# Expert-row gather moved from fp32 to split fp32r operands, with its buffers overlaid on mixer scratch and on the normalised rows

A Trainium2 kernel in raw Bass, reviewed for correctness before it was run.

## The reference

~~~python
import math
import jax, jax.numpy as jnp
from jax import lax
import numpy as np
D_MODEL = 1024
BATCH = 1
SEQ = 256
DEPTH = 1
BLOCK = 128
A_GROUPS = 4
A_GROUP_DIM = 128
A_WIDTH = A_GROUPS * A_GROUP_DIM
B_HEADS = 4
B_QK_DIM = 64
B_V_DIM = 2 * B_QK_DIM
B_QK_WIDTH = B_HEADS * 2 * B_QK_DIM
B_WIDTH = B_HEADS * B_V_DIM
C_HEADS = 8
C_HEAD_DIM = 64
C_WIDTH = C_HEADS * C_HEAD_DIM
N_BRANCHES = 3
GATE_WIDTH = N_BRANCHES * D_MODEL
IN_SPLITS = (A_WIDTH, A_WIDTH, B_QK_WIDTH, B_QK_WIDTH, B_WIDTH, C_WIDTH, C_WIDTH, C_WIDTH, GATE_WIDTH)
IN_WIDTH = 2 * A_WIDTH + 2 * B_QK_WIDTH + B_WIDTH + 3 * C_WIDTH + GATE_WIDTH
N_EXPERTS = 16
N_GROUPS = 4
EXPERTS_PER_GROUP = N_EXPERTS // N_GROUPS
TOP_K = 2
D_FF_EXPERT = 512
EPS = 1e-6
kernel_name = "hybrid_gated_gmlp_diffattn_stickbreak_groupmoe"
def rms_norm(x, g):
    xf = x.astype(jnp.float32)
    y = xf * lax.rsqrt(jnp.mean(xf * xf, axis=-1, keepdims=True) + EPS)
    return (y * g.astype(jnp.float32)).astype(x.dtype)
def alibi_slopes(n):
    start = 2.0 ** (-8.0 / n)
    return jnp.asarray([start ** (i + 1) for i in range(n)], dtype=jnp.float32)
def chunked_spatial_gating(u, v, w_s, b_s, g_v):
    bsz, seq, _ = u.shape
    u = jax.nn.gelu(u)
    v = rms_norm(jax.nn.gelu(v), g_v)
    vc = v.reshape(bsz, seq // BLOCK, BLOCK, A_GROUPS, A_GROUP_DIM)
    causal = jnp.tril(jnp.ones((BLOCK, BLOCK), dtype=bool))
    w = jnp.where(causal[None], w_s, 0).astype(v.dtype)
    mixed = jnp.einsum('gts,bcsgd->bctgd', w, vc) + b_s.T.astype(v.dtype)[None, None, :, :, None]
    return u * mixed.reshape(bsz, seq, A_WIDTH)
def diff_attention(q, k, v, lam, slopes):
    bsz, seq = q.shape[:2]
    nb = seq // BLOCK
    scale = B_QK_DIM ** -0.5
    qb = jnp.moveaxis(q.reshape(bsz, nb, BLOCK, B_HEADS, 2, B_QK_DIM), 1, 0)
    key_pos = jnp.arange(seq)
    def one_block(args):
        qblk, i = args
        q_pos = i * BLOCK + jnp.arange(BLOCK)
        dist = (q_pos[:, None] - key_pos[None, :]).astype(jnp.float32)
        s = jnp.einsum('bqhmd,bkhmd->bhmqk', qblk, k).astype(jnp.float32) * scale
        s = s - slopes[None, :, None, None, None] * dist
        s = jnp.where(dist >= 0, s, -jnp.inf)
        p = jax.nn.softmax(s, axis=-1)
        a = p[:, :, 0] - lam * p[:, :, 1]
        return jnp.einsum('bhqk,bkhe->bqhe', a.astype(v.dtype), v)
    out = lax.map(one_block, (qb, jnp.arange(nb)))
    return jnp.moveaxis(out, 0, 1).reshape(bsz, seq, B_HEADS, B_V_DIM)
def stick_breaking_attention(q, k, v):
    bsz, seq = q.shape[:2]
    nb = seq // BLOCK
    scale = C_HEAD_DIM ** -0.5
    qb = jnp.moveaxis(q.reshape(bsz, nb, BLOCK, C_HEADS, C_HEAD_DIM), 1, 0)
    key_pos = jnp.arange(seq)
    def one_block(args):
        qblk, i = args
        q_pos = i * BLOCK + jnp.arange(BLOCK)
        strict = q_pos[:, None] > key_pos[None, :]
        z = jnp.einsum('bqhd,bkhd->bhqk', qblk, k).astype(jnp.float32) * scale
        log_beta = jax.nn.log_sigmoid(z)
        log_keep = jnp.where(strict, log_beta - z, 0.0)
        after = lax.cumsum(log_keep, axis=3, reverse=True) - log_keep
        a = jnp.where(strict, jnp.exp(log_beta + after), 0.0)
        return jnp.einsum('bhqk,bkhd->bqhd', a.astype(v.dtype), v)
    out = lax.map(one_block, (qb, jnp.arange(nb)))
    return jnp.moveaxis(out, 0, 1).reshape(bsz, seq, C_WIDTH)
def hybrid_mixer(xn, w_in, w_s, b_s, g_v, diff_lambda, subln_g, w_up_a, w_up_b, w_up_c, w_out, lambda_init):
    bsz, seq, _ = xn.shape
    proj = xn @ w_in
    points, acc = [], 0
    for width in IN_SPLITS[:-1]:
        acc += width
        points.append(acc)
    ua, va, qb, kb, vb, qc, kc, vc, gl = jnp.split(proj, points, axis=-1)
    y_a = chunked_spatial_gating(ua, va, w_s, b_s, g_v)
    lamp = diff_lambda.astype(jnp.float32)
    lam = jnp.exp(jnp.sum(lamp[0] * lamp[1])) - jnp.exp(jnp.sum(lamp[2] * lamp[3])) + lambda_init
    o_b = diff_attention(qb.reshape(bsz, seq, B_HEADS, 2, B_QK_DIM),
                         kb.reshape(bsz, seq, B_HEADS, 2, B_QK_DIM),
                         vb.reshape(bsz, seq, B_HEADS, B_V_DIM),
                         lam, alibi_slopes(B_HEADS))
    y_b = (rms_norm(o_b, subln_g) * (1.0 - lambda_init)).reshape(bsz, seq, B_WIDTH)
    y_c = stick_breaking_attention(qc.reshape(bsz, seq, C_HEADS, C_HEAD_DIM),
                                   kc.reshape(bsz, seq, C_HEADS, C_HEAD_DIM),
                                   vc.reshape(bsz, seq, C_HEADS, C_HEAD_DIM))
    g = jax.nn.sigmoid(gl.reshape(bsz, seq, N_BRANCHES, D_MODEL))
    merged = g[:, :, 0] * (y_a @ w_up_a) + g[:, :, 1] * (y_b @ w_up_b) + g[:, :, 2] * (y_c @ w_up_c)
    return merged @ w_out
def grouped_moe(xn, router_w, router_bias, w1, w3, w2):
    bsz, seq, d = xn.shape
    xt = xn.reshape(-1, d)
    aff = jax.nn.sigmoid((xt @ router_w).astype(jnp.float32))
    sel = aff + router_bias.astype(jnp.float32)
    grouped = sel.reshape(-1, N_GROUPS, EXPERTS_PER_GROUP)
    group_score = lax.top_k(grouped, TOP_K)[0].sum(-1)
    best = jnp.argmax(group_score, axis=-1)
    cand = jnp.take_along_axis(grouped, best[:, None, None], axis=1)[:, 0]
    _, local = lax.top_k(cand, TOP_K)
    idx = best[:, None] * EXPERTS_PER_GROUP + local
    w = jnp.take_along_axis(aff, idx, axis=1)
    w = w / jnp.sum(w, axis=-1, keepdims=True)
    gate = jnp.sum(jax.nn.one_hot(idx, N_EXPERTS, dtype=jnp.float32) * w[..., None], axis=1)
    h = jax.nn.silu(jnp.einsum('td,edf->tef', xt, w1)) * jnp.einsum('td,edf->tef', xt, w3)
    h = h * gate[:, :, None].astype(h.dtype)
    y = jnp.einsum('tef,efd->td', h, w2)
    return y.reshape(bsz, seq, d)
def setup_inputs(seed: int = 0) -> dict:
    key = jax.random.key(seed)
    ks = jax.random.split(key, 20)
    f32 = jnp.float32
    resid = (2 * DEPTH) ** -0.5
    nrm = lambda k, shape, s: jax.random.normal(k, shape, dtype=f32) * s
    return {
        "x": nrm(ks[0], (BATCH, SEQ, D_MODEL), 1.0),
        "norm_mix_gain": 1.0 + nrm(ks[1], (DEPTH, D_MODEL), 0.02),
        "w_in": nrm(ks[2], (DEPTH, D_MODEL, IN_WIDTH), D_MODEL ** -0.5),
        "gmlp_w_s": nrm(ks[3], (DEPTH, A_GROUPS, BLOCK, BLOCK), BLOCK ** -0.5),
        "gmlp_b_s": 1.0 + nrm(ks[4], (DEPTH, A_GROUPS, BLOCK), 0.02),
        "gmlp_v_gain": 1.0 + nrm(ks[5], (DEPTH, A_WIDTH), 0.02),
        "diff_lambda": nrm(ks[6], (DEPTH, 4, B_QK_DIM), 0.1),
        "diff_subln_gain": 1.0 + nrm(ks[7], (DEPTH, B_V_DIM), 0.02),
        "w_up_a": nrm(ks[8], (DEPTH, A_WIDTH, D_MODEL), A_WIDTH ** -0.5),
        "w_up_b": nrm(ks[9], (DEPTH, B_WIDTH, D_MODEL), B_WIDTH ** -0.5),
        "w_up_c": nrm(ks[10], (DEPTH, C_WIDTH, D_MODEL), C_WIDTH ** -0.5),
        "w_out": nrm(ks[11], (DEPTH, D_MODEL, D_MODEL), D_MODEL ** -0.5 * resid),
        "norm_ffn_gain": 1.0 + nrm(ks[12], (DEPTH, D_MODEL), 0.02),
        "router_w": nrm(ks[13], (D_MODEL, N_EXPERTS), D_MODEL ** -0.5),
        "router_bias": nrm(ks[14], (N_EXPERTS,), 0.01),
        "moe_w1": nrm(ks[15], (DEPTH, N_EXPERTS, D_MODEL, D_FF_EXPERT), D_MODEL ** -0.5),
        "moe_w3": nrm(ks[16], (DEPTH, N_EXPERTS, D_MODEL, D_FF_EXPERT), D_MODEL ** -0.5),
        "moe_w2": nrm(ks[17], (DEPTH, N_EXPERTS, D_FF_EXPERT, D_MODEL), D_FF_EXPERT ** -0.5 * resid),
        "final_gain": 1.0 + nrm(ks[18], (D_MODEL,), 0.02),
    }
def reference(x, norm_mix_gain, w_in, gmlp_w_s, gmlp_b_s, gmlp_v_gain, diff_lambda, diff_subln_gain,
              w_up_a, w_up_b, w_up_c, w_out, norm_ffn_gain, router_w, router_bias,
              moe_w1, moe_w3, moe_w2, final_gain):
    for l in range(DEPTH):
        lambda_init = 0.8 - 0.6 * math.exp(-0.3 * l)
        h = x + hybrid_mixer(rms_norm(x, norm_mix_gain[l]), w_in[l], gmlp_w_s[l], gmlp_b_s[l], gmlp_v_gain[l],
                             diff_lambda[l], diff_subln_gain[l], w_up_a[l], w_up_b[l], w_up_c[l], w_out[l],
                             lambda_init)
        x = h + grouped_moe(rms_norm(h, norm_ffn_gain[l]), router_w, router_bias,
                            moe_w1[l], moe_w3[l], moe_w2[l])
    return rms_norm(x, final_gain)
_drawn_inputs = setup_inputs
def setup_inputs(seed=0):
    import zlib
    import numpy as np
    out = dict(_drawn_inputs(seed))
    spreads = {}
    factors = {'norm_mix_gain': 2.781,
     'gmlp_b_s': 19.294,
     'gmlp_v_gain': 27.903,
     'final_gain': 24.51,
     'diff_lambda': 5.671,
     'diff_subln_gain': 64.0,
     'norm_ffn_gain': 8.0,
     'router_bias': 4.012}
    for name, (base, spread) in spreads.items():
        noise = np.random.default_rng([zlib.crc32(name.encode()), seed]).standard_normal(out[name].shape)
        drawn = base * np.exp(spread * noise) if base else spread * noise
        out[name] = __import__('jax').numpy.asarray(drawn.astype(out[name].dtype))
    for name, factor in factors.items():
        out[name] = (out[name] * factor).astype(out[name].dtype)
    return out
~~~

## The kernel before

This version passed the check below.

Parts that the change does not touch are left out, as marked.

~~~python
from contextlib import ExitStack
import concourse.bass as bass
import concourse.mybir as mybir
F32 = mybir.dt.float32
F32R = mybir.dt.float32r
I32 = mybir.dt.int32
ALU = mybir.AluOpType
ACT = mybir.ActivationFunctionType
AX = mybir.AxisListType
P = 128
EPS = 1e-6
LAMBDA_INIT = 0.8 - 0.6
MASKED = -1e30
def trunk(nc, x, norm_mix_gain, w_in, gmlp_w_s, gmlp_b_s, gmlp_v_gain, diff_lambda, diff_subln_gain,
          w_up_a, w_up_b, w_up_c, w_out, norm_ffn_gain, router_w, router_bias,
          moe_w1, moe_w3, moe_w2, final_gain, out):
    T, D = x.shape[1], x.shape[2]
    TT, KD = T // P, D // P
    NG = gmlp_w_s.shape[1]
    AW = NG * P
    BH, BQ = 4, 64
    CH, CD = 8, 64
    E = router_w.shape[1]
    EG = 4
    NGR = E // EG
    F = moe_w1.shape[3]
    KF = F // P
    PAIRS = E // 2
    J = 64
    PASSES = PAIRS + 2 * T // J
    W3 = 3 * P
    B_SCALE, C_SCALE = BQ ** -0.5, CD ** -0.5
    SLOPES = [(2.0 ** (-8.0 / BH)) ** (i + 1) for i in range(BH)]
    RING, MIX_RING = 8, 4
    W1_SLOTS, W3_SLOTS, W2_SLOTS = ((4, 5), (1, 2)), (0, 3), (6, 7)
    CW = 512
    UA, VA, QB, KB, VB, QC, KC, VC = range(8)
    PROJ = [QB, KB, VB, QC, KC, VC, VA, UA]
    BRANCHES = [("B", 10, w_up_b), ("C", 12, w_up_c), ("A", 8, w_up_a)]
# ... lines 40 to 49 left out
    NC = len(chunks)
    split_order = [i for i in range(NC) if i not in up_chunk.values()]
    NH_IN = 2 * len([i for i in split_order if i < out_chunk])
    MASKS_AT = 4
    HALF = CW // 2
    NH = 2 * len(split_order)
    assert D // CW == 2 and F == CW and PAIRS % 2 == 0
    TIMELINE = [("proj", (0, 0)), ("proj", (0, 1)), ("proj", (1, 0)), ("proj", (1, 1)), ("ws_turn", 0),
# ... lines 58 to 79 left out
    with ExitStack() as ctx:
        def sb(name, shape, dt=F32):
            return ctx.enter_context(nc.sbuf_tensor(name, shape, dt))
        def sem(name):
            return ctx.enter_context(nc.semaphore(name))
        base = (nc.sbuf_base + 31) // 32 * 32
        ring_slab = sb("ring_slab", [P, RING * 4096 + 8192])
        SLOT = 4096 * 4
        def at(name, shape, offset, dt=F32R):
            return nc.alloc_sbuf_tensor_at(name, shape, dt, offset=base + offset)
        ring = at("ring", [P, RING, 4096], 0, F32)
        shared = MIX_RING * SLOT
        w_hi = [at(f"w_hi{b}", [P, KD, HALF], shared + b * SLOT // 2) for b in range(2)]
        w_lo = [at(f"w_lo{b}", [P, KD, HALF], shared + SLOT + b * SLOT // 2) for b in range(2)]
        x_hi = at("x_hi", [P, KD, T], shared + 2 * SLOT)
        x_lo = at("x_lo", [P, KD, T], shared + 2 * SLOT + SLOT // 2)
        b_bias = at("b_bias", [P, BH, W3], shared + 3 * SLOT, F32)
        o_b = at("o_b", [P, TT, BH, P], shared + 3 * SLOT + 4 * BH * W3, F32)
        prob = at("prob", [P, 4, W3], shared + 3 * SLOT + 4 * (BH * W3 + TT * BH * P), F32)
        WORK = RING * SLOT
        u_hi = [at("u_hi0", [P, 4, HALF], WORK + 4 * 1024), at("u_hi1", [P, 4, HALF], shared + 3 * SLOT)]
        u_lo = [at("u_lo0", [P, 4, HALF], WORK + 4 * 2048),
                at("u_lo1", [P, 4, HALF], shared + 3 * SLOT + 4 * BH * W3)]
        y_hi = {name: at("y_hi_" + name, [P, 4, T], WORK + 4 * o)
                for name, o in (("B", 4096), ("C", 5120), ("A", 6144))}
        y_lo = {name: at("y_lo_" + name, [P, 4, T], WORK + 4 * o)
                for name, o in (("B", 0), ("C", 3072), ("A", 7168))}
        merged_hi_parts = [at("merged_hi0", [P, 4, T], WORK),
                           at("merged_hi1", [P, 4, T], shared + 3 * SLOT + 4 * (BH * W3 + TT * BH * P))]
        merged_lo = at("merged_lo", [P, KD, T], WORK + 4 * 4096)
        ye_hi = at("ye_hi", [P, D], WORK + 4 * 2048)
        ye_lo = at("ye_lo", [P, D], WORK + 4 * 6144)
        selT = at("selT", [P, T], WORK + 4 * 4608)
        h_sb = sb("h_sb", [P, TT, D])
        xn = sb("xn", [P, TT, D])
        mergedT = xn[:, :, :].rearrange("p a (b t) -> p (a b) t", t=T)
        work = at("work", [P, 8192], WORK, F32)
        qbT = work[:, 0:1024].rearrange("p (h t) -> p h t", t=T)
        kbT = work[:, 1024:2048].rearrange("p (h t) -> p h t", t=T)
        vb = work[:, 2048:3072].rearrange("p (a n) -> p a n", a=TT)
        qcT = work[:, 3072:4096].rearrange("p (h t) -> p h t", t=T)
        kcT = work[:, 4096:5120].rearrange("p (h t) -> p h t", t=T)
        vc = work[:, 5120:6144].rearrange("p (a n) -> p a n", a=TT)
        va = work[:, 6144:7168].rearrange("p (a n) -> p a n", a=TT)
        uT = work[:, 7168:8192].rearrange("p (g t) -> p g t", t=T)
        yT = {"A": uT, "B": qbT, "C": qcT}
        hT = work[:, 6144:8192].rearrange("p (k t) -> p k t", t=T)
        xgT = work[:, 0:1024].rearrange("p (k j) -> p k j", j=2 * J)
        silu = work[:, 1024:1024 + F]
        he = work[:, 1536:1536 + F]
        heT = work[:, 3072:3584].rearrange("p (f j) -> p f j", j=2 * J)
        sel = work[:, 4096:4352]
        gated = work[:, 4352:4608]
        scratch = work[:, 3072:4096]
        def merged_hi(k):
            return merged_hi_parts[k // 4][:, k % 4, :]
        gain = sb("gain", [P, D])
        v_gain = sb("v_gain", [P, AW])
        sub_gain = sb("sub_gain", [P, 1])
        lam_in = sb("lam_in", [P, 4, BQ])
        b_row = sb("b_row", [1, NG * P])
        rw = sb("rw", [P, KD, E])
        ffn_gain = sb("ffn_gain", [P, KD])
        rbias = sb("rbias", [P, E])
        wsT = sb("wsT", [P, NG, P])
        ident = sb("ident", [P, P])
        ones = sb("ones", [P, P])
        from_here = sb("from_here", [P, P])
        before = sb("before", [P, P])
        c_mask = sb("c_mask", [P, W3])
        iota_i = sb("iota_i", [P, T + J], I32)
        iota = sb("iota", [P, T + J])
        diff = sb("diff", [P, 2, W3])
        diffT = sb("diffT", [P, 2, W3])
        dist = diffT[:, 0, :]
        dist_i = diffT[:, 1, :].bitcast(I32)
        ws = o_b[:, 0, :, :]
        gate = sb("gate", [P, 2, T])
        gated_up = sb("gated_up", [P, 2, T])
        st = sb("st", [P, 128])
        rt = work[:, 4864:4864 + 20 * TT * E].rearrange("p (r n) -> p r n", n=TT * E)
        tab = sb("tab", [P, 16])
        gate_col = sb("gate_col", [P, 1])
        PAIR, ODD, NTH, UP_TO, W1_FIRST = range(5)
        plan_f = sb("plan_f", [P, 5, PASSES + 1])
        plan = sb("plan", [1, 5, PASSES + 1], I32)
        sums = sb("sums", [P, 3, 2 * PAIRS])
        bank = ctx.enter_context(nc.psum_tensor("bank", [P, 8, 512], F32))
        PJ, UP, SC, TR, OV = 0, 2, 4, 6, 7
        slot_full = [sem(f"slot_full{s}") for s in range(RING)]
        w2_left = [sem(f"w2_left{e}") for e in range(2)]
        w3_top = [sem(f"w3_top{e}") for e in range(2)]
        ld_x = [sem(f"ld_x{a}") for a in range(TT)]
        ld_gain, ld_small, ld_ws, ld_ffn, ld_final, first_half = (
# ... lines 174 to 184 left out
        w_hi_ready, w_lo_ready = sem("w_hi_ready"), sem("w_lo_ready")
        u_hi_ready, u_lo_ready, y_split_done = sem("u_hi_ready"), sem("u_lo_ready"), sem("y_split_done")
        proj_done = sem("proj_done")
        pj_taken = [sem("pj_taken0"), sem("pj_taken1")]
        b_scored, b_max, b_exp, b_comb, b_diff, b_turned, b_turn_taken = (
            sem(n) for n in ("b_scored", "b_max", "b_exp", "b_comb", "b_diff", "b_turned", "b_turn_taken"))
        b_ov, b_ov_a, b_ov_d, b_normed, b_nturned, b_ready = (
            sem(n) for n in ("b_ov", "b_ov_a", "b_ov_d", "b_normed", "b_nturned", "b_ready"))
        c_scored, c_z, c_sp, c_summed, c_lo, c_prob, c_ov, c_ready = (
            sem(n) for n in ("c_scored", "c_z", "c_sp", "c_summed", "c_lo", "c_prob", "c_ov", "c_ready"))
        c_abs = sem("c_abs")
        a_gelu, a_vn, a_mixed, a_ready = (sem(n) for n in ("a_gelu", "a_vn", "a_mixed", "a_ready"))
        up_done, up_taken, merged, merged_split = (
            sem(n) for n in ("up_done", "up_taken", "merged", "merged_split"))
        out_done, h_ready, rows_ready = sem("out_done"), sem("h_ready"), sem("rows_ready")
        xn2_ready, turned2, turn2_a, turn2_d = (sem(n) for n in ("xn2_ready", "turned2", "turn2_a", "turn2_d"))
        nrs_ready, finished = sem("nrs_ready"), sem("finished")
        routed, aff_exp, masked, chosen_ready, pos_done, planned = (
            sem(n) for n in ("routed", "aff_exp", "masked", "chosen_ready", "pos_done", "planned"))
        stored = sem("stored")
        events = [sem(n) for n in ("sel", "gated", "gathered", "xg_a", "xg_d", "w1_done", "w3_done", "silu", "he",
                                   "he_turned", "heT", "gt_turned", "gt", "y_done", "ye_a", "ye_d")]
        (sel_ready, gated_ready, gathered, xg_a, xg_d, w1_done, w3_done, silu_ready, he_ready,
         he_turned, heT_ready, gt_turned, gt_ready, y_done, ye_a, ye_d) = events
        def full_at(i):
            return slot_full[i % MIX_RING], 16 * (i // MIX_RING + 1)
        def half_at(q):
            return full_at(split_order[q // 2]) if q else (first_half, 16)
        def half_read(q):
            n = q - 2 * len(PROJ)
            if q >= NH_IN:
# ... lines 216 to 223 left out
        def slot(i, k):
            return ring[:, i % MIX_RING, :].rearrange("p (k n) -> p k n", k=k)
        def u_quarter(r):
            return slot(up_chunk[BRANCHES[r // 4][0]], 4)[:, :, (r % 4) * HALF:(r % 4 + 1) * HALF]
        def before_experts(j):
            return len([i for i in range(NC) if i % MIX_RING == j]) if j < MIX_RING else 0
        SS, MS, RS, NRS = 0, 8, 16, 20
        LAMP, LAME, NLAM = 24, 26, 28
        NMAX, SUM, COEF = 32, 40, 48
        SSB, MSB, RSB = 56, 64, 72
        SSV, MSV, RSV = 80, 82, 84
        def col(c, n=1):
            return st[:, c:c + n]
        def out_view(q, a):
            return bank[:, 2 * q + a, 0:HALF]
        mix_scratch = diffT[:, :, :].rearrange("p m n -> p (m n)")[:, 0:AW]
        sub_gain_scaled = st[:, 90:91]
        def proj_dst(c, half):
            dst = {UA: uT, VA: va, QB: qbT, KB: kbT, VB: vb, QC: qcT, KC: kcT, VC: vc}[PROJ[c]]
            if PROJ[c] in (VA, VB, VC):
                return dst[:, :, half * HALF:(half + 1) * HALF]
            return dst[:, 2 * half:2 * half + 2, :]
        def bank_view(c, half):
            return bank[:, PJ + half, :].rearrange("p (h t) -> p h t", t=T)
        def all_passes(eng, expert_pass):
            eng.wait_ge(planned, 1)
            passes = eng.value_load(plan[0:1, UP_TO, PAIRS - 1:PAIRS], min_val=PAIRS, max_val=PASSES)
            with eng.Fori(0, passes) as n:
                expert_pass(n)
        def planned_value(eng, row, n, lo, hi):
            return eng.value_load(plan[0:1, row, bass.ds(n, 1)], min_val=lo, max_val=hi)
        block = ctx.enter_context(nc.Block())
        @block.sync
        def _(sp):
# ... lines 258 to 262 left out
            def expert_chunk(j, matrix, idx):
                sp.dma_start(ring[:, j, :].rearrange("p (k n) -> p k n", n=matrix.shape[3]),
                             matrix[0, idx].rearrange("(k p) n -> p k n", p=P)).then_inc(slot_full[j], 16)
            def w3_chunk(e, idx, b):
                ks = slice(b * KD // 2, (b + 1) * KD // 2)
                dst = ring[:, W3_SLOTS[e], :].rearrange("p (k n) -> p k n", n=F)[:, ks, :]
                sp.dma_start(dst, moe_w3[0, idx].rearrange("(k p) n -> p k n", p=P)[:, ks, :])\
                    .then_inc(slot_full[W3_SLOTS[e]] if b else w3_top[e], 16)
            def w2_chunk(e, idx, b):
                cols = slice(b * 512, (b + 1) * 512)
                dst = ring[:, W2_SLOTS[e], :].rearrange("p (k n) -> p k n", n=D)[:, :, cols]
                sp.dma_start(dst, moe_w2[0, idx].rearrange("(k p) n -> p k n", p=P)[:, :, cols])\
# ... lines 275 to 333 left out
            for a in range(TT):
                sp.wait_ge(rows_ready, a + 1)
                sp.dma_start(out[0, a * P:(a + 1) * P, :], xn[:, a, :]).then_inc(stored, 16)
            sp.wait_ge(stored, 16 * TT)
        @block.gpsimd
        def _(pool):
# ... lines 340 to 345 left out
            pool.iota(dist_i[:, 0:P], pattern=[[-1, P]], base=0, channel_multiplier=1).then_inc(pool_step, 1)
            pool.iota(dist_i[:, P:W3], pattern=[[-1, 2 * P]], base=P, channel_multiplier=1).then_inc(pool_step, 1)
            pool.iota(iota_i[:, :], pattern=[[1, T + J]], base=0, channel_multiplier=0).then_inc(pool_step, 1)
            pool.wait_ge(pool_step, 6)
# ... lines 350 to 380 left out
            for q in range(NH):
# ... lines 382 to 390 left out
                pool.tensor_tensor(w_lo[q % 2][:, :, :], w_half(q), w_hi[q % 2][:, :, :].bitcast(F32),
                                   ALU.subtract).then_inc(w_lo_ready, 1)
                r = q - 2 * len(PROJ)
                if 0 <= r < 4 * len(BRANCHES):
# ... lines 395 to 401 left out
                    pool.tensor_tensor(u_lo[r % 2][:, :, :], u_quarter(r), u_hi[r % 2][:, :, :].bitcast(F32),
                                       ALU.subtract).then_inc(u_lo_ready, 1)
            pool.wait_ge(ld_small, 16 * 7)
            pool.tensor_tensor(rw[:, :, :], rw[:, :, :], ffn_gain[:, :].unsqueeze(2).to_broadcast([P, KD, E]),
                               ALU.mult).then_inc(rw_scaled, 1)
            pool.wait_ge(xn2_ready, TT)
            pool.dma_start(gain[:, :], final_gain.partition_broadcast(P)).then_inc(ld_final, 16)
        @block.scalar
        def _(act):
# ... lines 411 to 424 left out
            for g in range(4):
                act.wait_ge(turned, g + 1)
                act.activation(x_hi[:, 2 * g:2 * g + 2, :], bank[:, SC + g, :].rearrange("p (k t) -> p k t", t=T),
                               ACT.Copy).then_inc(turn_taken_a, 1)
            act.preload_act_table_set("natural_log_exp_and_others")
            def proj(c, half):
                if half or PROJ[c] in (UA, VA):
                    return
                act.wait_ge(proj_done, 2 * c + 1)
                act.activation(proj_dst(c, half), bank_view(c, half), ACT.Copy).then_inc(pj_taken[0], 1)
            def b_scores(h):
                q = h % 2
# ... lines 437 to 445 left out
            def b_turn(h):
                act.wait_ge(b_turned, h + 1)
                if h >= 2:
                    act.wait_ge(b_ov, h - 1)
                act.activation(diffT[:, h % 2, :], bank[:, TR, 0:W3], ACT.Copy).then_inc(b_turn_taken, 1)
            def b_values(h):
                act.wait_ge(b_ov_d, h + 1)
# ... lines 453 to 479 left out
            def c_values(h):
                if h % 2:
                    act.wait_ge(c_ov, h + 1)
                    t = h // 2
                    act.activation(yT["C"][:, t, :], bank[:, OV, (t % 2) * T:(t % 2 + 1) * T],
                                   ACT.Copy).then_inc(c_ready, 1)
            def a_gelu_v(_):
                act.wait_ge(pj_taken[0], 7)
# ... lines 488 to 504 left out
            def gate_(b, d):
                n = KD * b + d
                act.wait_ge(proj_done, 16 + n + 1)
                if n >= 2:
                    act.wait_ge(up_taken, n - 1)
                act.activation(gate[:, n % 2, :], bank[:, PJ + n % 2, 0:T], ACT.Sigmoid)\
                   .then_inc(pj_taken[n % 2], 1)
            STEPS = {"proj": lambda i: proj(*i), "b_scores": b_scores, "b_turn": b_turn, "b_values": b_values,
                     "b_norm": b_norm, "b_done": b_done, "c_keep": c_keep, "c_logits": c_logits,
                     "c_values": c_values, "a_gelu_v": a_gelu_v, "a_norm": a_norm,
                     "a_gelu_u": a_gelu_u, "gate": lambda i: gate_(*i)}
            for step, i in TIMELINE:
                if step in STEPS:
                    STEPS[step](i)
            def turned_rows(a):
                act.wait_ge(turned2, 2 * a + 1)
                act.activation(hT[:, 0:4, a * P:(a + 1) * P], bank[:, SC + 2 * a, :].rearrange("p (k t) -> p k t", t=P),
                               ACT.Copy).then_inc(turn2_a, 1)
            act.preload_act_table_set("sqrt_and_others")
            act.wait_ge(merged, 2 * KD)
            for a in range(TT):
                act.wait_ge(h_ready, 7 + a)
                act.wait_ge(act_stat, 8 + a)
                square_sum(h_sb[:, a, :], col(SS + a), D)
                turned_rows(a)
            sqrt(col(RS, TT), col(MS, TT), 10)
            act.preload_act_table_set("natural_log_exp_and_others")
            act.wait_ge(routed, 1)
            act.wait_ge(nrs_ready, 1)
            for a in range(TT):
                act.activation(rt[:, 0, a * E:(a + 1) * E], bank[:, SC, a * E:(a + 1) * E], ACT.Exp,
                               scale=col(NRS + a)).then_inc(aff_exp, 1)
            def gathered_rows(n):
                act.wait_ge(gathered, 2 * n + 2)
                act.activation(xgT[:, 0:4, :], bank[:, 4, :].rearrange("p (k j) -> p k j", j=2 * J), ACT.Copy)\
                   .then_inc(xg_a, 1)
            def expert_pass(n):
                act.wait_ge(w1_done, n + 2)
                act.wait_ge(he_ready, n + 1)
                act.activation(silu, bank[:, 6, :], ACT.Silu).then_inc(silu_ready, 1)
                act.wait_ge(gt_turned, n + 2)
                act.activation(selT[:, :], bank[:, 4, 0:T], ACT.Copy)
                act.activation(gate_col[:, :], bank[:, 4, T:T + 1], ACT.Copy).then_inc(gt_ready, 1)
                act.wait_ge(he_turned, n + 2)
                act.activation(heT[:, :, :], bank[:, 6, :].rearrange("p (f j) -> p f j", j=2 * J),
                               ACT.Copy).then_inc(heT_ready, 1)
                gathered_rows(n + 1)
                for b in range(2):
                    act.wait_ge(y_done, 2 * n + 2 + b)
                    act.activation(ye_hi[:, b * 512:(b + 1) * 512], bank[:, 7 - b, :], ACT.Copy).then_inc(ye_a, 1)
            act.preload_act_table_set("silu_and_others")
            gathered_rows(0)
# ... lines 557 to 568 left out
        def _(dve):
# ... lines 570 to 577 left out
            def split(q):
# ... lines 579 to 584 left out
                if q == MASKS_AT:
                    dve.wait_ge(w_hi_ready, q + 1)
                    dve.wait_ge(w_lo_ready, q)
                    dve.tensor_tensor(w_lo[q % 2][:, :, :], w_half(q), w_hi[q % 2][:, :, :].bitcast(F32),
                                      ALU.subtract).then_inc(w_lo_ready, 1)
            dve.wait_ge(pool_step, 6)
            dve.tensor_copy(dist, dist_i).then_inc(consts_dve, 1)
# ... lines 592 to 603 left out
            for g in range(4):
                dve.wait_ge(turn_taken_a, g + 1)
                dve.tensor_tensor(x_lo[:, 2 * g:2 * g + 2, :],
                                  bank[:, SC + g, :].rearrange("p (k t) -> p k t", t=T),
                                  x_hi[:, 2 * g:2 * g + 2, :].bitcast(F32), ALU.subtract).then_inc(turn_taken_d, 1)
            split(1)
            def ws_turn(_):
# ... lines 611 to 633 left out
            def b_combine(h):
                q = h % 2
                if h == 0:
# ... lines 637 to 643 left out
                    dve.scalar_tensor_tensor(out=col(NLAM), in0=col(LAME + 1), scalar=-LAMBDA_INIT, in1=col(LAME),
                                             op0=ALU.add, op1=ALU.subtract).then_inc(consts_dve, 1)
                    dve.tensor_scalar(sub_gain_scaled, sub_gain[:, :], 1.0 - LAMBDA_INIT, None, ALU.mult)\
                       .then_inc(consts_dve, 1)
# ... lines 648 to 695 left out
            def c_logits(h):
                dve.wait_ge(c_summed, h + 1)
                dve.tensor_tensor(prob[:, h % 4, :], prob[:, h % 4, :], bank[:, UP + h % 2, 0:W3],
                                  ALU.subtract).then_inc(c_lo, 1)
            def a_norm(_):
                dve.wait_ge(act_stat, 7)
# ... lines 702 to 725 left out
            def y_split(b):
# ... lines 727 to 736 left out
                dve.tensor_tensor(y_lo[name][:, :, :], yT[name][:, :, :], y_hi[name][:, :, :].bitcast(F32),
                                  ALU.subtract).then_inc(y_split_done, 1)
                if b == 0:
                    u_split(0)
                    u_split(1)
            def gate_(b, d):
# ... lines 743 to 760 left out
                if b == 2:
# ... lines 762 to 764 left out
                    dve.tensor_tensor(merged_lo[:, d, :], mergedT[:, d, :], merged_hi(d).bitcast(F32),
                                      ALU.subtract).then_inc(merged_split, 1)
            STEPS = {"proj": lambda i: proj(*i), "ws_turn": ws_turn, "b_scores": b_scores,
                     "b_combine": b_combine, "b_values": b_values,
# ... lines 769 to 791 left out
            for a in range(TT):
                dve.scalar_tensor_tensor(out=xn[:, a, :], in0=h_sb[:, a, :], scalar=col(RS + a),
                                         in1=gain[:, :], op0=ALU.mult, op1=ALU.mult).then_inc(xn2_ready, 1)
            n_step = [0]
            def step(ins):
# ... lines 797 to 811 left out
            NGT = TT * NGR
# ... lines 813 to 830 left out
            def first_of_max(oh, v, n, w, m):
                def view(ap):
                    return ap.rearrange("p (a e) -> p a e", e=n)
                def wide(ap):
                    return ap.unsqueeze(2).to_broadcast([P, TT, n])
                step(dve.tensor_reduce(m, view(v), AX.X, ALU.max))
                tt(view(w), view(v), wide(m), ALU.is_equal)
                tt(view(w), view(w), tab[:, 0:n].unsqueeze(1).to_broadcast([P, TT, n]), ALU.mult)
                step(dve.tensor_reduce(m, view(w), AX.X, ALU.max))
                tt(view(oh), view(w), wide(m), ALU.is_equal)
            first_of_max(small(10, NGT), small(9, NGT), NGR, small(11, NGT), small(12, TT))
            ts(small(11, NGT), small(10, NGT), -MASKED, MASKED, ALU.mult, ALU.add)
            tt(by_group(r(2)), by_group(r(2)), small(11, NGT).unsqueeze(2).to_broadcast([P, NGT, EG]), ALU.add)
            first_of_max(r(13), r(2), E, r(14), small(12, TT))
            step(dve.scalar_tensor_tensor(out=r(2), in0=r(13), scalar=2 * MASKED, in1=r(2),
# ... lines 846 to 851 left out
            step(dve.reciprocal(small(16, TT), small(12, TT)))
            pair_order = "p (a q e) -> p a q e"
            dst17 = rt[:, 17, :].rearrange("p (q a e) -> p a q e", a=TT, e=2)
            dst18 = rt[:, 18, :].rearrange("p (q a e) -> p a q e", a=TT, e=2)
            for a in range(TT):
                ts(dst17[:, a], r(14).rearrange(pair_order, a=TT, e=2)[:, a], rt[:, 16, a:a + 1], None, ALU.mult)
            dve.wait_ge(pos_done, 1)
            tt(r(19), bank[:, SC, 0:TT * E], r(13), ALU.mult)
            for a in range(TT):
                step(dve.scalar_tensor_tensor(out=dst18[:, a], in0=r(19).rearrange(pair_order, a=TT, e=2)[:, a],
                                              scalar=-1.0, in1=r(13).rearrange(pair_order, a=TT, e=2)[:, a],
                                              op0=ALU.add, op1=ALU.add))
            def pick(row, pair):
                cols = slice(0, 4) if pair is None else bass.ds(pair * 4, 4)
                return rt[:, row, cols].unsqueeze(2).to_broadcast([P, 4, J])
            sel4 = sel.rearrange("p (a j) -> p a j", j=J)
            gated4 = gated.rearrange("p (a j) -> p a j", j=J)
            def select(pair, nth):
                cols = iota[:, 0:J] if nth is None else iota[:, bass.ds(nth * J, J)]
                dve.tensor_tensor(sel4, cols.unsqueeze(1).to_broadcast([P, 4, J]), pick(18, pair), ALU.is_equal)\
                   .then_inc(sel_ready, 1)
            def gate_rows(pair, m):
                dve.wait_ge(sel_ready, m + 2)
                dve.tensor_tensor(gated4, sel4, pick(17, pair), ALU.mult).then_inc(gated_ready, 1)
            def gathered_rows(n):
                dve.wait_ge(gathered, 2 * n + 3)
                dve.tensor_copy(xgT[:, 4:8, :], bank[:, 5, :].rearrange("p (k j) -> p k j", j=2 * J))\
                   .then_inc(xg_d, 1)
            most = tab[:, 0:PAIRS]
            step(dve.tensor_reduce(most, bank[:, SC + 1, 0:E].rearrange("p (q e) -> p q e", e=2), AX.X, ALU.max))
            select(None, None)
            gate_rows(None, 0)
            NP = PASSES + 1
            full = work[:, 5504:5504 + 3 * PAIRS].rearrange("p (q c) -> p q c", c=3)
            over = work[:, 5536:5536 + NP * PAIRS].rearrange("p (n q) -> p n q", q=PAIRS)
            weighed = work[:, 5536 + NP * PAIRS:5536 + 2 * NP * PAIRS].rearrange("p (n q) -> p n q", q=PAIRS)
            tt(full, most.unsqueeze(2).to_broadcast([P, PAIRS, 3]),
               iota[:, J:T:J].unsqueeze(1).to_broadcast([P, PAIRS, 3]), ALU.is_gt)
            extra = sums[:, 0, PAIRS:2 * PAIRS]
            step(dve.tensor_reduce(extra, full, AX.X, ALU.add))
# ... lines 892 to 899 left out
            tt(up_to, up_to, iota[:, 1:1 + PAIRS], ALU.add)
            tt(over, iota[:, 0:NP].unsqueeze(2).to_broadcast([P, NP, PAIRS]),
               up_to.unsqueeze(1).to_broadcast([P, NP, PAIRS]), ALU.is_ge)
            pair_row, odd_row, nth_row = (plan_f[:, i, :] for i in (PAIR, ODD, NTH))
            dve.tensor_reduce(pair_row, over, AX.X, ALU.add).then_inc(masked, 1)
# ... lines 905 to 909 left out
            tt(nth_row, nth_row, pair_row, ALU.add)
            dve.tensor_tensor(nth_row, iota[:, 0:NP], nth_row, ALU.subtract).then_inc(masked, 1)
            n_step[0] += 1
            dve.scalar_tensor_tensor(out=odd_row, in0=odd_row, scalar=-2.0, in1=pair_row,
# ... lines 914 to 918 left out
            def expert_pass(n):
# ... lines 920 to 930 left out
                for b in range(2):
                    dve.wait_ge(ye_a, 2 * n + 2 + b)
                    cols = slice(b * 512, (b + 1) * 512)
                    dve.tensor_tensor(ye_lo[:, cols], bank[:, 7 - b, :], ye_hi[:, cols].bitcast(F32),
                                      ALU.subtract).then_inc(ye_d, 1)
                gathered_rows(n + 1)
            all_passes(dve, expert_pass)
# ... lines 938 to 947 left out
        def _(pe):
# ... lines 949 to 1104 left out
            STEPS = {"proj": lambda i: proj(*i), "ws_turn": ws_turn, "b_scores": b_scores, "b_turn": b_turn,
# ... lines 1106 to 1121 left out
            for q in range(4):
# ... lines 1123 to 1127 left out
                for a in range(TT):
                    rows = slice(a * P, (a + 1) * P)
                    for k in range(KD):
                        if q == 0 and a == 0:
                            pe.wait_ge(merged_split, 2 * k + 2)
                        hi, lo = merged_hi(k)[:, rows], merged_lo[:, k, rows]
                        for part, (mp, wp) in enumerate(((hi, w_hi[w]), (lo, w_hi[w]), (hi, w_lo[w]))):
                            ins = pe.matmul(out_view(q, a), mp, wp[:, k, :],
                                            start=(k + part == 0), stop=(k == KD - 1 and part == 2))
                    ins.then_inc(out_done, 1)
            turn_rows(0)
# ... lines 1139 to 1147 left out
            def sums_start(banks):
                for b in banks:
                    pe.matmul(bank[:, b, :], ident[:, :], h_sb[:, b % 2, b // 2 * CW:(b // 2 + 1) * CW],
                              start=True, stop=True)
            sums_start(range(3))
            pe.wait_ge(chosen_ready, 1)
            chosen = rt[:, 13, :]
            pe.matmul(bank[:, SC, 0:2 * E], before[:, :], chosen, start=True, stop=False, skip_group_check=True)
            pe.matmul(bank[:, SC, E:2 * E], ones[:, :], chosen[:, 0:E], start=False, stop=True, skip_group_check=True)
            pe.matmul(bank[:, SC + 1, 0:E], ones[:, :], chosen[:, 0:E], start=True, stop=False)
            pe.matmul(bank[:, SC + 1, 0:E], ones[:, :], chosen[:, E:2 * E], start=False, stop=True)\
              .then_inc(pos_done, 1)
            sums_start(range(3, 4))
            def gather(b, ks):
                for k in ks:
                    for a in range(TT):
                        ins = pe.matmul(bank[:, 4 + b, k * P:(k + 1) * P],
                                        xn[:, a, (4 * b + k) * P:(4 * b + k + 1) * P],
                                        sel[:, a * 2 * J:(a + 1) * 2 * J], start=(a == 0), stop=(a == TT - 1))
                if ks[-1] == 3:
                    ins.then_inc(gathered, 1)
            def two_experts(dst, lhsT, rhs, tiles, second_half=()):
                for k in range(tiles):
                    if k == 4:
                        for wait in second_half:
                            pe.wait_ge(*wait)
                    for e in range(2):
                        last = pe.matmul(bank[e * J:(e + 1) * J, dst, :], lhsT[:, k, e * J:(e + 1) * J],
                                         rhs[e][:, k, :], start=(k == 0), stop=(k == tiles - 1))
                return last
            def landed(slots, loads):
                for j in slots:
                    pe.wait_ge(slot_full[j], loads + 16 * before_experts(j))
            def matrices(slots, k):
                return [ring[:, j, :].rearrange("p (k n) -> p k n", k=k) for j in slots]
            def expert_pass(n):
                pair = planned_value(pe, PAIR, n, 0, PAIRS - 1)
                odd = planned_value(pe, ODD, n, 0, 1)
                pe.wait_ge(xg_a, n + 2)
                pe.wait_ge(ye_d, 2 * n + 1)
                with pe.If(odd > 0):
                    landed(W1_SLOTS[1], pair * 8 + 8)
                    two_experts(6, xgT, matrices(W1_SLOTS[1], KD), KD, [(xg_d, n + 2)]).then_inc(w1_done, 1)
                with pe.Else():
                    landed(W1_SLOTS[0], pair * 8 + 16)
                    two_experts(6, xgT, matrices(W1_SLOTS[0], KD), KD, [(xg_d, n + 2)]).then_inc(w1_done, 1)
                pe.wait_ge(gated_ready, n + 2)
                for a in range(TT):
                    pe.transpose(bank[:, 4, a * P:(a + 1) * P], sel[:, a * 2 * J:(a + 1) * 2 * J], ident[:, :])
                for a in range(TT):
                    ins = pe.matmul(bank[:, 4, T:T + 1], gated[:, a * 2 * J:(a + 1) * 2 * J], ones[:, 0:1],
                                    start=(a == 0), stop=(a == TT - 1))
                ins.then_inc(gt_turned, 1)
                for top in w3_top:
                    pe.wait_ge(top, pair * 16 + 16)
                two_experts(7, xgT, matrices(W3_SLOTS, KD), KD,
                            [(slot_full[j], pair * 16 + 16 + 16 * before_experts(j)) for j in W3_SLOTS])\
                    .then_inc(w3_done, 1)
                pe.wait_ge(gt_ready, n + 2)
# ... lines 1207 to 1214 left out
                for left in w2_left:
                    pe.wait_ge(left, pair * 16 + 16)
                w2 = matrices(W2_SLOTS, KF)
                for b in range(2):
                    if b:
                        landed(W2_SLOTS, pair * 16 + 16)
                    two_experts(7 - b, heT, [w[:, :, b * 512:(b + 1) * 512] for w in w2], KF).then_inc(y_done, 1)
                for b in range(2):
                    for ready, y in ((ye_a, ye_hi), (ye_d, ye_lo)):
                        if b and y is ye_lo:
                            gather(1, range(4))
                        pe.wait_ge(ready, 2 * n + 2 + b)
                        for a in range(TT):
                            pe.matmul(bank[:, 2 * b + a, :], selT[:, a * P:(a + 1) * P],
                                      y[:, b * 512:(b + 1) * 512], start=False, stop=False,
                                      skip_group_check=True)
            pe.wait_ge(sel_ready, 2)
            gather(0, range(4))
            gather(1, range(4))
            all_passes(pe, expert_pass)
            pe.matmul(bank[:, 4, 0:P], ident[:, :], ident[:, :], start=True, stop=True).then_inc(finished, 1)
_INS = ["x", "norm_mix_gain", "w_in", "gmlp_w_s", "gmlp_b_s", "gmlp_v_gain", "diff_lambda", "diff_subln_gain",
        "w_up_a", "w_up_b", "w_up_c", "w_out", "norm_ffn_gain", "router_w", "router_bias",
        "moe_w1", "moe_w3", "moe_w2", "final_gain"]
def kernel(**inputs):
    import numpy as np
    import concourse.bacc as bacc
    from concourse.bass_utils import run_bass_kernel_spmd as run
    nc = bacc.Bacc("TRN2", target_bir_lowering=False, num_devices=1)
    arrays, args = {}, []
    for name in _INS:
        a = np.ascontiguousarray(inputs[name])
        arrays["in_" + name] = a
        args.append(nc.dram_tensor("in_" + name, a.shape, mybir.dt.from_np(a.dtype), kind="ExternalInput").ap())
    args.append(nc.dram_tensor("out_0", inputs["x"].shape, F32, kind="ExternalOutput").ap())
# ... lines 1250 to 1253 left out
~~~

## The change

The gather that collects each expert pair's tokens is a one-hot matmul over the normalised rows, until now in plain fp32. The change rounds the rows into an fp32r high part and an fp32r remainder, and writes the 0/1 selection as fp32r, so two fp32r products per tile give the same sum at near-fp32 accuracy. To take no new SBUF, the high part lies over the finished mixer scratch (`diff`, `diffT`, `gate`, `gated_up`, now one `mix_slab`) and the remainder overwrites `xn` in place. Two semaphores, `xn2_hi` and `xn2_lo`, together with the existing `xn2_ready`, hand the rows from VectorE to ScalarE, back to VectorE, and on to TensorE.

~~~diff
--- before.py
+++ after.py
@@ -110,9 +110,12 @@
         ye_hi = at("ye_hi", [P, D], WORK + 4 * 2048)
         ye_lo = at("ye_lo", [P, D], WORK + 4 * 6144)
         selT = at("selT", [P, T], WORK + 4 * 4608)
         h_sb = sb("h_sb", [P, TT, D])
-        xn = sb("xn", [P, TT, D])
+        def based(name, shape):
+            begins = (nc.sbuf_base + 31) // 32 * 32
+            return sb(name, shape), begins
+        xn, xn_begins = based("xn", [P, TT, D])
         mergedT = xn[:, :, :].rearrange("p a (b t) -> p (a b) t", t=T)
         work = at("work", [P, 8192], WORK, F32)
         qbT = work[:, 0:1024].rearrange("p (h t) -> p h t", t=T)
         kbT = work[:, 1024:2048].rearrange("p (h t) -> p h t", t=T)
@@ -148,15 +151,19 @@
         before = sb("before", [P, P])
         c_mask = sb("c_mask", [P, W3])
         iota_i = sb("iota_i", [P, T + J], I32)
         iota = sb("iota", [P, T + J])
-        diff = sb("diff", [P, 2, W3])
-        diffT = sb("diffT", [P, 2, W3])
+        mix_slab, mix_begins = based("mix_slab", [P, 4 * W3 + 4 * T])
+        diff = mix_slab[:, 0:2 * W3].rearrange("p (a n) -> p a n", a=2)
+        diffT = mix_slab[:, 2 * W3:4 * W3].rearrange("p (a n) -> p a n", a=2)
         dist = diffT[:, 0, :]
         dist_i = diffT[:, 1, :].bitcast(I32)
         ws = o_b[:, 0, :, :]
-        gate = sb("gate", [P, 2, T])
-        gated_up = sb("gated_up", [P, 2, T])
+        gate = mix_slab[:, 4 * W3:4 * W3 + 2 * T].rearrange("p (a n) -> p a n", a=2)
+        gated_up = mix_slab[:, 4 * W3 + 2 * T:4 * W3 + 4 * T].rearrange("p (a n) -> p a n", a=2)
+        xn_hi = nc.alloc_sbuf_tensor_at("xn_hi", [P, TT, D], F32R, offset=mix_begins)
+        xn_lo = nc.alloc_sbuf_tensor_at("xn_lo", [P, TT, D], F32R, offset=xn_begins)
+        sel_r = at("sel_r", [P, 4 * J], WORK + 4 * 4096)
         st = sb("st", [P, 128])
         rt = work[:, 4864:4864 + 20 * TT * E].rearrange("p (r n) -> p r n", n=TT * E)
         tab = sb("tab", [P, 16])
         gate_col = sb("gate_col", [P, 1])
@@ -196,8 +203,9 @@
         a_gelu, a_vn, a_mixed, a_ready = (sem(n) for n in ("a_gelu", "a_vn", "a_mixed", "a_ready"))
         up_done, up_taken, merged, merged_split = (
             sem(n) for n in ("up_done", "up_taken", "merged", "merged_split"))
         out_done, h_ready, rows_ready = sem("out_done"), sem("h_ready"), sem("rows_ready")
+        xn2_hi, xn2_lo = sem("xn2_hi"), sem("xn2_lo")
         xn2_ready, turned2, turn2_a, turn2_d = (sem(n) for n in ("xn2_ready", "turned2", "turn2_a", "turn2_d"))
         nrs_ready, finished = sem("nrs_ready"), sem("finished")
         routed, aff_exp, masked, chosen_ready, pos_done, planned = (
             sem(n) for n in ("routed", "aff_exp", "masked", "chosen_ready", "pos_done", "planned"))
@@ -235,9 +243,9 @@
         def col(c, n=1):
             return st[:, c:c + n]
         def out_view(q, a):
             return bank[:, 2 * q + a, 0:HALF]
-        mix_scratch = diffT[:, :, :].rearrange("p m n -> p (m n)")[:, 0:AW]
+        mix_scratch = mix_slab[:, 2 * W3:2 * W3 + AW]
         sub_gain_scaled = st[:, 90:91]
         def proj_dst(c, half):
             dst = {UA: uT, VA: va, QB: qbT, KB: kbT, VB: vb, QC: qcT, KC: kcT, VC: vc}[PROJ[c]]
             if PROJ[c] in (VA, VB, VC):
@@ -533,8 +541,11 @@
             act.wait_ge(nrs_ready, 1)
             for a in range(TT):
                 act.activation(rt[:, 0, a * E:(a + 1) * E], bank[:, SC, a * E:(a + 1) * E], ACT.Exp,
                                scale=col(NRS + a)).then_inc(aff_exp, 1)
+            for a in range(TT):
+                act.wait_ge(xn2_ready, a + 1)
+                act.activation(xn_hi[:, a, :], xn[:, a, :], ACT.Copy).then_inc(xn2_hi, 1)
             def gathered_rows(n):
                 act.wait_ge(gathered, 2 * n + 2)
                 act.activation(xgT[:, 0:4, :], bank[:, 4, :].rearrange("p (k j) -> p k j", j=2 * J), ACT.Copy)\
                    .then_inc(xg_a, 1)
@@ -863,13 +874,18 @@
                                               op0=ALU.add, op1=ALU.add))
             def pick(row, pair):
                 cols = slice(0, 4) if pair is None else bass.ds(pair * 4, 4)
                 return rt[:, row, cols].unsqueeze(2).to_broadcast([P, 4, J])
+            for a in range(TT):
+                dve.wait_ge(xn2_hi, a + 1)
+                dve.tensor_tensor(xn_lo[:, a, :], xn[:, a, :], xn_hi[:, a, :].bitcast(F32), ALU.subtract)\
+                   .then_inc(xn2_lo, 1)
             sel4 = sel.rearrange("p (a j) -> p a j", j=J)
+            sel4_r = sel_r[:, :].rearrange("p (a j) -> p a j", j=J)
             gated4 = gated.rearrange("p (a j) -> p a j", j=J)
             def select(pair, nth):
                 cols = iota[:, 0:J] if nth is None else iota[:, bass.ds(nth * J, J)]
-                dve.tensor_tensor(sel4, cols.unsqueeze(1).to_broadcast([P, 4, J]), pick(18, pair), ALU.is_equal)\
+                dve.tensor_tensor(sel4_r, cols.unsqueeze(1).to_broadcast([P, 4, J]), pick(18, pair), ALU.is_equal)\
                    .then_inc(sel_ready, 1)
             def gate_rows(pair, m):
                 dve.wait_ge(sel_ready, m + 2)
                 dve.tensor_tensor(gated4, sel4, pick(17, pair), ALU.mult).then_inc(gated_ready, 1)
@@ -1159,12 +1175,14 @@
               .then_inc(pos_done, 1)
             sums_start(range(3, 4))
             def gather(b, ks):
                 for k in ks:
+                    cols = slice((4 * b + k) * P, (4 * b + k + 1) * P)
                     for a in range(TT):
-                        ins = pe.matmul(bank[:, 4 + b, k * P:(k + 1) * P],
-                                        xn[:, a, (4 * b + k) * P:(4 * b + k + 1) * P],
-                                        sel[:, a * 2 * J:(a + 1) * 2 * J], start=(a == 0), stop=(a == TT - 1))
+                        for part in (xn_hi, xn_lo):
+                            ins = pe.matmul(bank[:, 4 + b, k * P:(k + 1) * P], part[:, a, cols],
+                                            sel_r[:, a * 2 * J:(a + 1) * 2 * J], start=(a == 0 and part is xn_hi),
+                                            stop=(a == TT - 1 and part is xn_lo))
                 if ks[-1] == 3:
                     ins.then_inc(gathered, 1)
             def two_experts(dst, lhsT, rhs, tiles, second_half=()):
                 for k in range(tiles):
@@ -1228,8 +1246,9 @@
                             pe.matmul(bank[:, 2 * b + a, :], selT[:, a * P:(a + 1) * P],
                                       y[:, b * 512:(b + 1) * 512], start=False, stop=False,
                                       skip_group_check=True)
             pe.wait_ge(sel_ready, 2)
+            pe.wait_ge(xn2_lo, TT)
             gather(0, range(4))
             gather(1, range(4))
             all_passes(pe, expert_pass)
             pe.matmul(bank[:, 4, 0:P], ident[:, :], ident[:, :], start=True, stop=True).then_inc(finished, 1)
~~~

## The check

The check is the build for the chip, then a run in the instruction-level simulator with its race detector on. The run must end, and the outputs must be finite and agree with the reference within bounds. The ways it can end:

A. it passes
B. a data race: two accesses to the same memory (SBUF, PSUM or DRAM) that nothing orders, a PSUM bank conflict among them
C. a semaphore race: a wait that different increments can meet, or an increment or clear that is not ordered with a wait and can change what the wait sees
D. deadlock or hang: instructions wait on each other for ever, whether the build finds the cycle, the simulator stops, or the run times out
E. NaN or inf turns up in an output or on the way
F. wrong values: finite, but they differ from the reference by more than the check allows
G. a read of memory that was never written or still holds another tile's data, or an access out of bounds
H. the build refuses the kernel: no space, an operand or instruction that the hardware rules do not allow, or a check of the builder such as low-precision accumulation
I. the chip stops the program with an error

## The review, before the run

**Placement (least trusted).** `xn_hi` and `xn_lo` sit at addresses that `based` computes from `nc.sbuf_base` before each allocation.
- This needs `sbuf_base` to be the live allocation pointer. If it were a constant, both tensors would land on the ring. The older `base` line uses the same 32-byte round-up, which suits a moving pointer, but no code shown proves it.
- In front of `xn` stand `ring_slab` (163840 bytes) and `h_sb` (8192 bytes), so `xn_begins` is aligned and `xn_lo` covers `xn` exactly.
- `mix_slab` has 4*384 + 4*256 = 2560 words and `xn_hi` needs 2048. A start 28 bytes late, caused by the 4-byte `sub_gain`, would still fit.
- `sel_r` at `WORK + 4 * 4096` with 256 words is exactly `work[:, 4096:4352]`.

**`xn_hi` over mixer scratch.** ScalarE writes it.
- The last earlier users are ScalarE's `gate` writes and VectorE's reads of `gate` and `gated_up`.
- ScalarE has already passed `act.wait_ge(merged, 2 * KD)`, which is 16, and then waits on `xn2_ready`, which VectorE raises after its gate steps.
- The `diff`/`diffT` transposes and value matmuls end upstream of the branch outputs that feed `merged`.
- In the code shown, nothing in the slab is used during the expert loop. `gated` and `gate_col` are other buffers, and `scratch` is in `work`.

**`xn_lo` in place.** The sequence is as follows.
- VectorE writes `xn` and raises `xn2_ready`. ScalarE waits for `a + 1`, copies, and raises `xn2_hi`. VectorE waits for `a + 1`, subtracts, and raises `xn2_lo`.
- The ScalarE read therefore precedes the overwrite, and VectorE's read of its own earlier write is ordered through ScalarE.
- Input and output share identical addresses. `y_lo["B"]` over `qbT` is the same idiom in the version that passed.
- No other reader of fp32 `xn` is visible at this stage. The router's `hT` is copied from PSUM, where TensorE transposes `h_sb`, so it cannot come from these rows. The later writes to `xn` are the final rows, after the passes.

**Counts.** `xn2_ready`, `xn2_hi` and `xn2_lo` each reach TT = 2. `pe.wait_ge(xn2_lo, TT)` stands before the first gather, and the parts never change afterwards, so gathers inside the loop need no further wait.

**Deadlock.** ScalarE raises both `aff_exp` before waiting on `xn2_ready`. VectorE raises `xn2_ready` before the routing arithmetic that uses the affinities. VectorE's wait on `xn2_hi` comes after `pos_done`, which does not depend on the gather. There is no cycle.

**Selection buffer.** Every `select` now writes through `sel_r`. `gate_rows` and the PE transposes read the same bytes as fp32 under the unchanged `sel_ready` and `gated_ready` waits. The gather keeps its position, so reuse ordering is unchanged.

**PSUM.** Each 128-column group now has four matmuls. `start` is set only at `a == 0` with `xn_hi`, and `stop` only at `a == 1` with `xn_lo`. Groups run one after another. The Trainium skill's PSUM page says a starting matmul clears the bank's written bits but not its data, so finished columns keep their values.

**Dtypes.** All three operands have fp32r producers: a ScalarE Copy, a VectorE subtract, and `is_equal`. Both matmul sides are fp32r. A moving width of 128 is narrower than the 256 or 512 of the fp32r calls shown; no rule shown forbids it. The skill's ScalarE page says copy is in every table set, so the new Copy needs no switch.

**Numerics.** 0 and 1 are exact in fp32r. At most the rounding of the remainder can be lost, so two products suffice. The router does not use these parts, so expert choice cannot flip.

**Views.** `diff`, `diffT`, `gate` and `gated_up` become access patterns of the old shapes. `mix_scratch` keeps words 768 to 1280, the start of `diffT`.

Chances: A 84, B 4, C 1, D 2, E 1, F 3, G 1, H 4, I 0.

Forecast: A

## The result

The version read memory that it had not written, or went out of bounds.

~~~text
RuntimeError: Attempt to read data for sbuf tensor work_75 (id: 35) accessed memory that's potentially conflicting with
  - sel_r_78 (line 89, 
~~~

## The repair

A later version passed the same check. Against the failing version:

~~~diff
--- before.py
+++ after.py
@@ -125,19 +125,18 @@
         vc = work[:, 5120:6144].rearrange("p (a n) -> p a n", a=TT)
         va = work[:, 6144:7168].rearrange("p (a n) -> p a n", a=TT)
         uT = work[:, 7168:8192].rearrange("p (g t) -> p g t", t=T)
         yT = {"A": uT, "B": qbT, "C": qcT}
         hT = work[:, 6144:8192].rearrange("p (k t) -> p k t", t=T)
         xgT = work[:, 0:1024].rearrange("p (k j) -> p k j", j=2 * J)
         silu = work[:, 1024:1024 + F]
         he = work[:, 1536:1536 + F]
         heT = work[:, 3072:3584].rearrange("p (f j) -> p f j", j=2 * J)
-        sel = work[:, 4096:4352]
         gated = work[:, 4352:4608]
         scratch = work[:, 3072:4096]
         def merged_hi(k):
             return merged_hi_parts[k // 4][:, k % 4, :]
         gain = sb("gain", [P, D])
         v_gain = sb("v_gain", [P, AW])
         sub_gain = sb("sub_gain", [P, 1])
         lam_in = sb("lam_in", [P, 4, BQ])
         b_row = sb("b_row", [1, NG * P])
@@ -157,18 +156,19 @@
         diffT = mix_slab[:, 2 * W3:4 * W3].rearrange("p (a n) -> p a n", a=2)
         dist = diffT[:, 0, :]
         dist_i = diffT[:, 1, :].bitcast(I32)
         ws = o_b[:, 0, :, :]
         gate = mix_slab[:, 4 * W3:4 * W3 + 2 * T].rearrange("p (a n) -> p a n", a=2)
         gated_up = mix_slab[:, 4 * W3 + 2 * T:4 * W3 + 4 * T].rearrange("p (a n) -> p a n", a=2)
         xn_hi = nc.alloc_sbuf_tensor_at("xn_hi", [P, TT, D], F32R, offset=mix_begins)
         xn_lo = nc.alloc_sbuf_tensor_at("xn_lo", [P, TT, D], F32R, offset=xn_begins)
         sel_r = at("sel_r", [P, 4 * J], WORK + 4 * 4096)
+        sel = sel_r[:, :].bitcast(F32)
         st = sb("st", [P, 128])
         rt = work[:, 4864:4864 + 20 * TT * E].rearrange("p (r n) -> p r n", n=TT * E)
         tab = sb("tab", [P, 16])
         gate_col = sb("gate_col", [P, 1])
         PAIR, ODD, NTH, UP_TO, W1_FIRST = range(5)
         plan_f = sb("plan_f", [P, 5, PASSES + 1])
         plan = sb("plan", [1, 5, PASSES + 1], I32)
         sums = sb("sums", [P, 3, 2 * PAIRS])
         bank = ctx.enter_context(nc.psum_tensor("bank", [P, 8, 512], F32))
~~~

## Which parts matter

Each of these was run through the same check:

- only the part of the repair at lines 166 to 166 (from `st = sb("st", [P, 128])`) of the failing version: passed the check

## Why

**The fault.** After the change, one 256-word region has two names, and the write and some of the reads use different ones.

- `sel = work[:, 4096:4352]` is a view of the tensor `work`, which starts at `WORK`.
- `sel_r = at("sel_r", [P, 4 * J], WORK + 4 * 4096)` is a separate tensor. With `J = 64` it has 256 words, so it covers exactly the words 4096 to 4352 of `work`.

The change moved the write to the new name: `dve.tensor_tensor(sel4_r, ...)` in `select`. It also moved the gather, which reads `sel_r[:, a * 2 * J:(a + 1) * 2 * J]`. Two readers in the code shown stayed on the old name:

- `gate_rows` reads `sel4`, which is `sel.rearrange("p (a j) -> p a j", j=J)`.
- The transposes `pe.transpose(bank[:, 4, a * P:(a + 1) * P], sel[:, a * 2 * J:(a + 1) * 2 * J], ident[:, :])` read `sel`.

**How the message comes about.** Once `select` has written, the bytes belong to `sel_r`. Here a read through `work` then met another tensor's data, and the simulator refused that one: "Attempt to read data for sbuf tensor work_75". The conflicting tensor it names is `sel_r_78`. Counted from the omission markers, the "line 89" beside it is the `return nc.alloc_sbuf_tensor_at(...)` inside `at`, where `sel_r` is created.

On VectorE, `select(None, None)` is followed directly by `gate_rows(None, 0)`. The transposes wait on `gated_ready`, which `gate_rows` raises. Of the visible readers, `gate_rows` is therefore the likely first one. The message is cut off before any reading instruction, so this is an inference.

**Why the earlier overlays passed.** `merged_lo` also covers these words. Before the change, `select` wrote `sel` through `work` after `merged_lo` was finished, so the reads through `work` matched the last writer. `y_lo["B"]` covers `qbT` in the same way; there the old name is read in the very instruction that writes the new one, and the later readers of `y_lo` are in lines left out.

**The repair.** The line `sel = sel_r[:, :].bitcast(F32)` makes `sel` a view of the tensor that is written. `sel4` and the transposes then read fp32 through `sel_r`, with the same address, shape and bits. The part run decides it: this line alone passed the check. Deleting the earlier `sel = work[:, 4096:4352]` is tidying, because the later assignment in the same function replaces that name.

The repair changes no value, address or order. It gives writer and readers one owner, which is what the checker asks for. The order was already set by `sel_ready` and `gated_ready`. The rest of the change (`xn_hi`, `xn_lo`, `mix_slab`, the new semaphores, the four-matmul groups) stands untouched in the version that passed.

**Not settled.** The evidence does not show which reader raised the error. Moving only one of the two readers to the new name was not run.

## On a chip

Probably only the checker objects: by the code, `sel_r` and `work[:, 4096:4352]` are the same addresses, and the existing semaphores order the write before the reads. The passing repair reads those same bits as fp32, so on a chip the old name should yield the same 0s and 1s. This rests on the code; no chip run is shown.

## The review in hindsight

The review looked straight at the fault and closed it in one sentence: "`gate_rows` and the PE transposes read the same bytes as fp32 under the unchanged `sel_ready` and `gated_ready` waits." It took equal bytes plus correct ordering as enough. It never asked under which tensor the bytes had been written and under which they were read. It had even worked out that `sel_r` is exactly `work[:, 4096:4352]`, and counted that as a sign of safety.

The code shows the missing step. In the other places shown where an fp32r tensor is read back as fp32, the kernel goes through the tensor that was written, for example `w_hi[q % 2][:, :, :].bitcast(F32)`, `y_hi[name][:, :, :].bitcast(F32)`, `merged_hi(d).bitcast(F32)`, and the new `xn_hi[:, a, :].bitcast(F32)`. In the code shown, only `sel` went back to a view of `work`.

The `y_lo["B"]` precedent was sound for the in-place `xn_lo`, where the old name is last read by the instruction that makes the new write, until the final rows are written through `xn` again. It did not carry over to `sel`, whose old name is read after the write.

The review gave its least trust to `based` and `nc.sbuf_base`, which the repair leaves alone, and gave G a chance of 1.

## What to carry to other kernels

When a change lays a new tensor over part of an old one and moves the write to the new name, list every remaining reader of the old name. Check that each one whose read of the shared bytes the simulator checks is done by the new write, or reads bytes that the old name has written again since, or is moved to a view of the written tensor, for example with `bitcast`; the order by semaphores has to be checked as well. Matching addresses and correct semaphores do not satisfy a simulator that tracks which tensor owns the bytes.
